# A change to a kernel

A Trainium2 kernel in raw Bass. Each change is traced through the code before it is run; then its result is given, and at the end why.

## The inputs

From the reference program:

~~~python
D_MODEL = 1024
BATCH = 1
SEQ = 512
DEPTH = 1
N_META = 16
CHUNK = 64
N_PAD = CHUNK - N_META
GLA_HEADS = 4
GLA_DK = 128
GLA_DV = 256
GLA_KEY = GLA_HEADS * GLA_DK
GLA_VAL = GLA_HEADS * GLA_DV
GATE_RANK = 16
GATE_TAU = 16.0
SSM_WIDTH = D_MODEL
SSM_GROUP = 16
SSM_GROUPS = SSM_WIDTH // SSM_GROUP
SSM_STATE = 64
D_FF = 4 * D_MODEL
EPS = 1e-6
Q_END = GLA_KEY
K_END = Q_END + GLA_KEY
V_END = K_END + GLA_VAL
R_END = V_END + GLA_VAL
A_END = R_END + GATE_RANK
U_END = A_END + SSM_WIDTH
G1_END = U_END + D_MODEL
IN_WIDTH = G1_END + D_MODEL
N_HEADS = 8
QK_NOPE_DIM = 64
QK_ROPE_DIM = 32
V_HEAD_DIM = 64
Q_LORA_RANK = 384
KV_LORA_RANK = 256
ROPE_BASE = 10000.0
Q_BLOCK = 128
QK_DIM = QK_NOPE_DIM + QK_ROPE_DIM
ATTN_WIDTH = N_HEADS * V_HEAD_DIM
CONV_CHANNELS = 512
CONV_KERNEL = 31
N_GROUPS = 4
EXPERTS_PER_GROUP = 8
TOP_K_IN_GROUP = 2
D_EXPERT = 128
IN_COLS = Q_LORA_RANK + KV_LORA_RANK + QK_ROPE_DIM + 2 * CONV_CHANNELS + 2 * D_MODEL
def setup_inputs(seed=0):
    out = dict(first_inputs(seed))
    for name, value in second_inputs(seed + 1).items():
        if name != "x":
            out[name + "_2"] = value
    return out
def setup_inputs(seed=0):
    import zlib
    import numpy as np
    out = dict(_drawn_inputs(seed))
    spreads = {}
    factors = {'a_re': 8.0,
     'b_re': 3.301,
     'b_im': 3.365,
     'c_re': 3.314,
     'c_im': 3.359,
     'b_glu': 4.515,
     'ada_b_2': 5.447,
     'norm1_g_2': 8.0,
     'norm2_g_2': 8.0,
     'q_norm_g_2': 8.0,
     'w_uq_2': 4.716,
     'kv_norm_g_2': 8.0,
     'conv_b_2': 8.0,
     'conv_ln_g_2': 8.0,
     'conv_ln_b_2': 8.0,
     'router_group_b_2': 8.0,
     'router_expert_b_2': 8.0,
     'final_norm_g_2': 2.754}
    for name, (base, spread) in spreads.items():
        noise = np.random.default_rng([zlib.crc32(name.encode()), seed]).standard_normal(out[name].shape)
        drawn = base * np.exp(spread * noise) if base else spread * noise
        out[name] = __import__('jax').numpy.asarray(drawn.astype(out[name].dtype))
    for name, factor in factors.items():
        out[name] = (out[name] * factor).astype(out[name].dtype)
    return out
~~~

## The kernel

This version passes the check below. Parts that the changes do not touch are left out, as marked.

~~~python
from contextlib import ExitStack
import math
import numpy as np
import concourse.bass as bass
from concourse import mybir
F32 = mybir.dt.float32
I32 = mybir.dt.int32
U32 = mybir.dt.uint32
F32R = mybir.dt.float32r
BF16 = mybir.dt.bfloat16
ALU = mybir.AluOpType
ACT = mybir.ActivationFunctionType
AX = mybir.AxisListType.X
EPS = 1e-6
NT = 528
RING = 3
MAGIC = 12582912.0
C1, C2, C3 = 6.28125, 0.0019350051879882812, 3.0199159819e-07
PI_IN = 3.1415925
BIG = -3.0e38
VEC = [("g_mix_pre", 8), ("b_gate", 4), ("gla_norm_g", 8), ("d_skip", 8), ("b_glu", 16), ("g_mix_post", 8),
       ("g_ffn_pre", 8), ("g_ffn_post", 8), ("c_2", 8), ("ada_b_2", 48), ("norm1_g_2", 8), ("norm2_g_2", 8),
# ... lines 23 to 28 left out
NVEC = _o
CST = [("ident", 128), ("ones", 128), ("tril", 128), ("reset", NT), ("freq", 1), ("sign", 1), ("eps", 1), ("rev4", 4), ("rev8", 8)]
# ... lines 31 to 34 left out
NCST = _o
PLAN = ([("k", i) for i in range(2)] + [("v", i) for i in range(4)] + [("q", i) for i in range(2)]
# ... lines 37 to 51 left out
NU = len(PLAN)
WHOLE = ("ada",)
NB = 7
COLS = [("ex", i) for i in range(8)] + [("dn", i) for i in range(4)]
STREAM = []
# ... lines 57 to 62 left out
ROW = 1024 + 8
MC = 128 + 2 * 12 + NB
def program(nc, W, wmoe, mcst, vecs, cst, xT, wal, wgu, bc, rw, posr, posc, xslot, yslot, out):
    ctx = ExitStack()
    with ctx:
        def sbt(name, shape, dt=F32):
            return ctx.enter_context(nc.sbuf_tensor(name, shape, dt))
        def semaphore(name):
            return ctx.enter_context(nc.semaphore(name))
        ENG = ["pe", "act", "dve", "pool", "sp"]
        sem = {e: semaphore("s_" + e) for e in ENG}
        s_ring = [semaphore(f"s_ring{i}") for i in range(RING)]
        s_gat = [semaphore(f"s_gat{i}") for i in range(RING + 3)]
        s_xs = [semaphore(f"s_xs{i}") for i in range(2)]
        s_back = [semaphore(f"s_back{i}") for i in range(4)]
        s_clear, s_scat, s_y, s_out = [semaphore("s_" + n) for n in ("clear", "scat", "y", "out")]
        queue = {e: [] for e in ENG}
        count = {e: 0 for e in ENG}
        def flat(w):
            if w is None:
                return []
            if isinstance(w, tuple):
                return [w]
            return [t for x in w for t in flat(x)]
        def emit(e, fn, w=None, inc=True):
            queue[e].append((flat(w), fn, inc))
            if inc:
                count[e] += 1
            return (sem[e], count[e])
        def now(e):
            return (sem[e], count[e])
        def step(e, fn, w=None):
            return emit(e, fn, [now(e), flat(w)])
        def act(o, i, f, w=None, **kw):
            return step("act", lambda g: g.activation(o, i, f, **kw), w)
        def tt(o, a, b, op, w=None, e="dve"):
            return step(e, lambda g: g.tensor_tensor(o, a, b, op), w)
        def ts(o, a, s1, s2, op0, op1=None, w=None, e="dve"):
            if op1 is None:
                return step(e, lambda g: g.tensor_scalar(o, a, s1, None, op0), w)
            return step(e, lambda g: g.tensor_scalar(o, a, s1, s2, op0, op1), w)
        def stt(o, a, s, b, op0, op1, w=None):
            return step("dve", lambda g: g.scalar_tensor_tensor(out=o, in0=a, scalar=s, in1=b, op0=op0, op1=op1), w)
        def cp(o, i, w=None, e="dve"):
            if e == "act":
                return act(o, i, ACT.Copy, w)
            return step(e, lambda g: g.tensor_copy(o, i), w)
        def red(o, i, op, w=None):
            return step("dve", lambda g: g.tensor_reduce(o, i, AX, op), w)
        def recip(o, i, w=None):
            return step("dve", lambda g: g.reciprocal(o, i), w)
        def zero(o, w=None, e="pool"):
            return step(e, lambda g: g.memset(o, 0.0), w)
        MUL, ADD, SUB, MAX = ALU.mult, ALU.add, ALU.subtract, ALU.max
        def mm(group, w=None):
            for n, (o, l, r, st, sp, *own) in enumerate(group):
                t = emit("pe", lambda g, o=o, l=l, r=r, st=st, sp=sp: g.matmul(
                    o, l, r, start=st, stop=sp, skip_group_check=True), [flat(w) if n == 0 else [], flat(own)],
                    n == len(group) - 1)
            return t
        def mm3(o, ls, rs, first=True, last=True, w=None):
            n = len(ls)
            out = []
            for k, ((lh, ll), (rh, rl)) in enumerate(zip(ls, rs)):
                out += [(o, lh, rh, first and k == 0, False, w[k] if w else None), (o, lh, rl, False, False),
                        (o, ll, rh, False, last and k == n - 1)]
            return out
        def tr(group, w=None):
            w = flat(w)
            for n, (o, i, idt) in enumerate(group):
                t = emit("pe", lambda g, o=o, i=i, idt=idt: g.transpose(o, i, idt), w if n == 0 else None,
                         n == len(group) - 1)
            return t
        banks = [ctx.enter_context(nc.psum_tensor(f"bank{i}", [128, 512], F32)) for i in range(8)]
        bfree = [None] * 8
        bnext = [0]
        def take():
            i = next(j % 8 for j in range(bnext[0], bnext[0] + 8) if bfree[j % 8] != "held")
            bnext[0] = i + 1
            f, bfree[i] = bfree[i], "held"
            return i, banks[i][:, :], f
        def give(i, t):
            bfree[i] = flat(t)
# ... lines 146 to 152 left out
        def load_unit(n, w):
            s = n % RING
            emit("sp", lambda g: g.dma_start(ringt[:, s, :], W[n]).then_inc(s_ring[s], 16), w, False)
        def landed(n):
            return (s_ring[n % RING], 16 * (n // RING + 1))
        ring_read = [None] * RING
        def release(n, t):
            ring_read[n % RING] = t
            if n + RING < NU:
                load_unit(n + RING, t)
        def split_unit(n):
            z = nsplit[0] % 2
            nsplit[0] += 1
            r = ringt[:, n % RING, :]
            t = act(wst[:, z, 0, :], r, ACT.Copy, [landed(n), wfree[z]])
            t = tt(wst[:, z, 1, :], r, wst[:, z, 0, :].bitcast(F32), SUB, t, low[0])
            release(n, t)
            ready[n] = (z, t)
# ... lines 171 to 185 left out
        def used(z, t):
            wfree[z] = t
# ... lines 188 to 192 left out
        ARENA = (nc.sbuf_top - base) // 32 * 8
        names = [0]
        def place(at, n, dt):
            names[0] += 1
            return nc.alloc_sbuf_tensor_at(f"a{names[0]}", [128, n], dt, offset=base + 4 * at)[:, :]
        spans = []
        def barrier():
            return [now(e) for e in ("pe", "act", "dve", "pool")]
        freed = []
        def al(*dims, dt=F32, by=("act", "dve", "pool"), top=False):
            size = int(np.prod(dims))
            n = (size + 7) // 8 * 8
# ... lines 205 to 230 left out
        def high_low(a):
            o, n, _ = where[id(a)]
            return place(o, int(np.prod(a.shape[1:])), F32R).rearrange("p (a b) -> p a b", b=a.shape[2])
        def drop(*aps, w=None):
            t = flat([barrier(), flat(w)])
            for a in aps:
                o, n, _ = where.pop(id(a))
                spans.remove((o, n))
                freed.append((o, n, t))
        def vec(name):
            o, n = VOFF[name]
            return vt[:, o:o + n]
        def con(name):
            o, n = COFF[name]
            return ct[:, o:o + n]
        n_ld = [0]
        def ld(o, i, w=None):
            s = semaphore(f"s_ld{n_ld[0]}")
            n_ld[0] += 1
            emit("sp", lambda g: g.dma_start(o, i).then_inc(s, 16), w, False)
            return (s, 16)
# ... lines 252 to 254 left out
        HT = al(8, NT)
# ... lines 256 to 262 left out
        def split(pair, src, w=None, e="dve"):
            t = act(pair[0], src, ACT.Copy, w)
            return tt(pair[1], src, pair[0].bitcast(F32), SUB, t, e)
        def sum_squares(acc, src, tmp, first, w=None):
            if first:
                return act(acc, src, ACT.Square, w)
            t = act(tmp, src, ACT.Square, [flat(w), now("dve")])
            return tt(acc, acc, tmp, ADD, t)
        def over_partitions(acc, rstd, t, dim):
            i, b, f = take()
            b = b[:, 0:acc.shape[1]]
            tm = mm([(b, ones, acc, True, True)], [t, t_c, f])
            return root(i, b, rstd, tm, dim)
        def root(i, b, rstd, tm, dim):
            t = act(rstd, b, ACT.Sqrt, [tm, t_c, now("dve")], scale=1.0 / dim, bias=con("eps"))
            give(i, t)
            return recip(rstd, rstd, t)
        def split_all(n, value, high, lower, eng=("dve", "pool")):
            t, out = [], []
            for k in range(n + 1):
                if k < n:
                    t.append(high(k, value(k)))
                if k:
                    out.append(lower(k - 1, t[k - 1], eng[(k - 1) % len(eng)]))
            return out
        def halves_of(h, l, src):
            return (lambda k, t: act(h[:, k, :], src[:, k, :], ACT.Copy, t),
                    lambda k, t, e: tt(l[:, k, :], src[:, k, :], h[:, k, :].bitcast(F32), SUB, t, e))
        def rms(src, n, acc, tmp, rstd, w, dim):
            for k in range(n):
                t = sum_squares(acc, src[:, k, :], tmp[:, k % 2, :], k == 0, w)
            return over_partitions(acc, rstd, t, dim)
# ... lines 295 to 312 left out
        def pairs(h, l, lo=0, hi=512, n=8):
            return [(h[:, k, lo:hi], l[:, k, lo:hi]) for k in range(n)]
# ... lines 315 to 339 left out
        def reduce_angle(r, th, n, w=None):
            ts(n, th, 1.0 / (2 * math.pi), MAGIC, MUL, ADD, w)
            ts(n, n, -MAGIC, None, ADD)
            stt(r, n, -C1, th, MUL, ADD)
            stt(r, n, -C2, r, MUL, ADD)
            stt(r, n, -C3, r, MUL, ADD)
            return ts(r, r, PI_IN, -PI_IN, ALU.min, MAX)
        def sin_cos(s, c, r, w):
            act(s, r, ACT.Sin, w)
            t = act(c, r, ACT.Abs)
            t = ts(c, c, -1.0, math.pi / 2, MUL, ADD, t)
            return act(c, c, ACT.Sin, t)
        K = al(4, NT)
        LA = al(4, NT)
        PW = al(9, 2, 32)
        NPW = al(9, 32)
# ... lines 356 to 359 left out
        def ssm_parameters():
# ... lines 361 to 371 left out
            for s in range(1, 8):
# ... lines 373 to 378 left out
                tt(PW[:, s + 1, 1, :], q1, q2, ADD)
            ts(NPW, PW[:, :, 0, :], -1.0, None, MUL)
            ts(L8i[:, 0, :], PW[:, 8, 1, :], -1.0, None, MUL)
            cp(L8i[:, 1, :], PW[:, 8, 1, :])
            ts(zr, lr, -1.0, None, ADD)
            tt(q1, ar, ar, MUL)
            tt(q2, ai, ai, MUL)
# ... lines 386 to 395 left out
        def to_k(j, b, t, lo, hi):
            return cp(K[:, j, lo:hi], b, t, "act")
# ... lines 398 to 407 left out
        def log_gate():
            for h in range(4):
                for lo, hi in ((0, 264), (264, NT)):
# ... lines 411 to 413 left out
                    tb = act(e1[:, h, lo:hi], b, ACT.Abs, tm, bias=bg[:, h:h + 1])
                    give(i, ts(LA[:, h, lo:hi], b, bg[:, h:h + 1], 0.0, ADD, ALU.min, tb))
            for h in range(4):
                act(e1[:, h, :], e1[:, h, :], ACT.Exp, scale=-1.0)
# ... lines 418 to 421 left out
        Q = al(4, 512)
        VV = al(4, 1024)
        VM = al(1024)
# ... lines 425 to 444 left out
        U = al(8, NT)
        O = al(8, 512)
        ex = al(3, NT)
        QK = al(4, 512)
        dc = al(2, 9)
        S = al(8, 256)
        SC = al(2, 512)
# ... lines 452 to 459 left out
        def chunks(a):
            return a.rearrange("p (c t) -> p c t", t=64)
# ... lines 462 to 482 left out
        def to_u(j, b, t, lo, hi):
            return cp(U[:, j, lo:hi], b, t, "act")
        t_oh = {}
        def head_norm(h):
            z = h % 2
            i, b, f = take()
            t = mm([(b, ones, QK[:, 2 * z + dv, :], dv == 0, dv == 1) for dv in range(2)], [pe_h[("s", h)], f])
            t = root(i, b, QK[:, 2 * z + 1, :], [t, now("pe")], 256)
            for dv in range(2):
                j = 2 * h + dv
                t_oh[h] = stt(O[:, j, :], O[:, j, :], vec("gla_norm_g")[:, j:j + 1], QK[:, 2 * z + 1, :], MUL, MUL, t)
            pe_h[h] = t_oh[h]
        rt = [LA[:, k, 0:512] for k in range(4)]
        def gate_r(j, b, t):
            z = j % 2
            act(rt[2 * z], b, ACT.Sigmoid, [t, rfree[z]])
            ta = cp(rt[2 * z + 1], b, None, "act")
            tt(rt[2 * z], rt[2 * z], rt[2 * z + 1], MUL, ta, "pool")
            rfree[z] = tt(O[:, j, :], O[:, j, :], rt[2 * z], MUL, t_oh[j // 2], "pool")
            return ta
        gla_prepare(0)
# ... lines 504 to 577 left out
        BC = al(4, 512, by=("sp",))
        t_bc = ld(BC, bc)
        tkeep = al(2, 512)
        G = [al(4, 8, 32) for _ in range(2)]
        D = [[al(2, 9, 32, top=True) for _ in range(2)] for _ in range(2)]
        Pt = al(2, 288)
        KT = al(8, 128, top=True)
# ... lines 585 to 588 left out
        def b16(a):
            return a.unsqueeze(2).to_broadcast([128, 32, 16])
# ... lines 591 to 598 left out
        def weights_in(cb, w):
            pw = [PW[:, 7::-1, k, 4 * cb:4 * cb + 4].rearrange("p j g -> p g j").unsqueeze(3).to_broadcast([128, 4, 8, 16])
                  for k in range(2)]
            bb = [x[:, 4 * cb:4 * cb + 4, :].unsqueeze(2).to_broadcast([128, 4, 8, 16]) for x in (br, bi_)]
            t1, t2 = [tw[:, k, :].rearrange("p (g j h) -> p g j h", g=4, j=8) for k in range(2)]
            for k, (x, y, op) in enumerate(((0, 1, SUB), (1, 0, ADD))):
                tt(t1, pw[0], bb[x], MUL)
                tt(t2, pw[1], bb[y], MUL)
                for hf in range(2):
                    p = slice(64 * hf, 64 * hf + 64)
                    t = tt(G[k][p, :, :, 16 * hf:16 * hf + 16], t1[p], t2[p], op, [t_z, w])
            return t
        def weights_out(hb, d, w, e):
            def powers(a):
                return a[:, :, 2 * hb:2 * hb + 2].rearrange("p j g -> p g j").unsqueeze(3).to_broadcast([128, 2, 9, 16])
            pr, pi, npr = powers(PW[:, :, 0, :]), powers(PW[:, :, 1, :]), powers(NPW)
            c_r, c_i = [x[:, 2 * hb:2 * hb + 2, :].unsqueeze(2).to_broadcast([128, 2, 9, 16]) for x in (cr, ci)]
            tmp = Pt if e == "pool" else tw
            t1, t2 = [tmp[:, k, 0:288].rearrange("p (g j h) -> p g j h", g=2, j=9) for k in range(2)]
            for k, (x, cx, cy) in enumerate(((pr, c_r, c_i), (npr, c_i, c_r))):
# ... lines 619 to 624 left out
        after = {"g": None, "d": None, "s": None, "y": None}
        t_d = [weights_out(0, D[0], None, "dve"), weights_out(1, D[1], None, "pool")]
        t_g = weights_in(0, None)
        head_norm(3)
        drop(QK, P32)
        SX = al(67, 2, 32)
        GT = [al(4, 128) for _ in range(4)]
        US = [al(132) for _ in range(4)]
        for cb in range(8):
# ... lines 634 to 661 left out
            if cb < 7:
                t_d = [weights_out(2 * cb + 2 + k, D[k], after["d"], "pool") for k in range(2)]
                t_g = weights_in(cb + 1, after["g"])
            b0, s0, f0 = take()
# ... lines 666 to 680 left out
        SZ = al(8, 512, by=("act",))
# ... lines 682 to 689 left out
        dread = [after["d"], after["d"], None, None]
        td0 = [weights_out(hb, D[hb], dread[hb], "pool") for hb in range(2)]
        low[0] = "pool"
        for i in range(2, 4):
            linear("r", i, gate_r, xr, t_xn)
        t_o = now("pool")
        for i in range(4):
            linear("zg", i, lambda j, b, t: act(SZ[:, j, :], b, ACT.Sigmoid, t), xr, t_xn)
        drop(LA)
        t_zg = now("act")
        for _ in range(2):
            D.append([al(2, 9, 32, by=("pool", "dve")) for _ in range(2)])
            for a in D[-1]:
                t_z = zero(a)
        gt = al(2, 512, by=("act", "dve"))
        def gelu(j):
            y, x = U[:, j, 16:NT], gt[:, j % 2, :]
            t = act(x, y, ACT.Square, now("dve"))
            ts(x, x, 0.044715, 1.0, MUL, ADD, t)
            t = tt(x, x, y, MUL)
            t = act(x, x, ACT.Sigmoid, t, scale=2 * math.sqrt(2 / math.pi))
            tt(y, x, y, MUL, t)
        def out_weights(cb):
            return [weights_out(hb, D[hb % 4], dread[hb % 4], "dve" if hb % 2 else "pool") for hb in (2 * cb, 2 * cb + 1)]
        td = td0
        for cb in range(8):
# ... lines 716 to 738 left out
        MX = SZ
# ... lines 740 to 750 left out
        def e_z(j, b, t):
            held[j] = act(sg[j % 2], b, ACT.Sigmoid, [t, free[j % 2]])
            return held[j]
        def e_a(j, b, t):
            free[j % 2] = stt(sg[2 + j % 2], b, bgl[:, j:j + 1], sg[j % 2], ADD, MUL, [t, held[j]])
            return free[j % 2]
        def e_b(j, b, t):
            ta = act(sg[4 + j % 2], b, ACT.Sigmoid, [t, now("dve")], bias=bgl[:, 8 + j:9 + j])
            tt(sg[2 + j % 2], sg[2 + j % 2], sg[4 + j % 2], MUL, ta)
            t = tt(MX[:, j, :], MX[:, j, :], sg[2 + j % 2], ADD)
            t_mx.append(split((mh[:, j, :], ml[:, j, :]), MX[:, j, :], t))
            return ta
# ... lines 763 to 767 left out
        XR = al(8, 512, by=("sp",))
        t_xr = [ld(XR[:, 4 * i:4 * i + 4, :], xT[:, 4 * i:4 * i + 4, 16:NT]) for i in range(2)]
        X = XR
        nrm = al(4, 512, by=("act", "dve"))
        rs = nrm[:, 3, :]
        def out_block(Z, j, b, t):
            t = cp(Z[:, j, :], b, t, "act")
            sum_squares(nrm[:, 2, :], Z[:, j, :], nrm[:, j % 2, :], j == 0)
            return t
        def add_norm(Z, g, w):
            t = over_partitions(nrm[:, 2, :], rs, [now("dve"), now("act")], 1024)
            i, b, f = take()
            tp = []
            for k in range(8):
                t1 = stt(Z[:, k, :], Z[:, k, :], g[:, k:k + 1], rs, MUL, MUL, [t, w])
                t2 = tt(X[:, k, :], X[:, k, :], Z[:, k, :], ADD, t1, "pool" if k % 2 else "dve")
                ta = act(nrm[:, k % 3, :], X[:, k, :], ACT.Square, [t2, tp[k - 3] if k > 2 else now("pe")])
                tp.append(mm([(b, ones, nrm[:, k % 3, :], k == 0, k == 7)], [ta, f]))
            return root(i, b, rs, tp[7], 1024)
        Z = al(8, 512, by=("act", "dve"))
# ... lines 788 to 796 left out
        adab = al(2048, by=("dve",))
        ft = nrm
        cact = small[:, 0:8]
        ta = act(cact, vec("c_2"), ACT.Sigmoid)
        t_ca = tt(cact, cact, vec("c_2"), MUL, ta)
        ffree = [None] * 2
        pe_f = [None]
        def relu2(j, b, t):
            z = j % 2
            r, q = ft[:, 2 * z, :], ft[:, 2 * z + 1, :]
            k = j % 16
            ta = act(r, b, ACT.Relu, [t, ffree[z], pe_f[0]])
            tb = act(fh[:, k, :], r, ACT.Square)
            tt(q, r, r, MUL, ta)
            ffree[z] = tt(fl[:, k, :], q, fh[:, k, :].bitcast(F32), SUB, tb)
            return ta
        def ada_unit():
            i = PLAN[upos[0]][1]
            n, u, tu = unit("ada", i)
            q, k = i // 8, i % 8
            if k == 0:
                t = ts(adab, u, cact[:, 0:1], None, MUL, None, [tu, t_ca, now("pe") if q else None])
            else:
                t = stt(adab, u, cact[:, k:k + 1], adab, MUL, ADD, tu)
            release(n, t)
            if k == 7:
                bi, b, f = take()
                tm = mm([(b[:, j:j + 1], adab[:, 128 * j:128 * j + 128], ones[:, 0:1], True, True) for j in range(16)], [t, f])
                give(bi, tt(adat[:, 16 * q:16 * q + 16], b[:, 0:16], vec("ada_b_2")[:, 16 * q:16 * q + 16], ADD, tm))
        for hf in range(2):
            for i in range(16):
                if i < 8:
                    linear("f1", 8 * hf + i, relu2, pairs(hh, hl), t_hn)
                    if i == 7:
                        t_h1 = [now("act"), now("dve")]
                else:
                    c, kg = (i - 8) // 2, (i - 8) % 2
                    z, u, tu = unit("f2", 8 * hf + i - 8)
                    u = u.rearrange("p a (k m) -> p a k m", k=8)
                    if kg == 0:
                        pair = [take() for _ in range(2)]
                    for j, (bi, b, f) in enumerate(pair):
                        ls = [(u[:, 0, k, 128 * j:128 * j + 128], u[:, 1, k, 128 * j:128 * j + 128]) for k in range(8)]
                        t = mm(mm3(b, ls, pairs(fh[:, 8 * kg:8 * kg + 8], fl[:, 8 * kg:8 * kg + 8]), kg == 0, kg == 1),
                               [tu, t_h1, f])
                        if kg == 1:
                            o = Z[:, 2 * c + j, :]
                            if hf == 0:
                                give(bi, cp(o, b, [t, t_hn], "act"))
                            else:
                                t2 = tt(o, o, b, ADD, [t, now("act")])
                                give(bi, t2)
                                jj = 2 * c + j
                                sum_squares(nrm[:, 2, :], o, nrm[:, jj % 2, :], jj == 0, t2)
                    used(z, t)
                    pe_f[0] = t
                if PLAN[upos[0]][0] == "ada":
                    ada_unit()
        drop(hh, hl, fh, fl, adab)
        t_rs = add_norm(Z, vec("g_ffn_post"), None)
        drop(Z)
        ada = [adat[:, 8 * k:8 * k + 8] for k in range(6)]
        g1, g2 = small[:, 8:16], small[:, 56:64]
        for gs, gn, sc in ((g1, "norm1_g_2", ada[1]), (g2, "norm2_g_2", ada[4])):
            ts(gs, sc, 1.0, None, ADD)
            tt(gs, gs, vec(gn), MUL)
        def modulate(tmp, k, gs, t):
            return stt(tmp, X[:, k, :], gs[:, k:k + 1], rs, MUL, MUL, t)
        hh, hl = al(8, 512, dt=F32R, by=("act",)), al(8, 512, dt=F32R, by=("dve",))
        mt = al(8, 512, by=("dve",))
        t_hb = split_all(
            8, lambda k: modulate(mt[:, k, :], k, g1, t_rs),
            lambda k, t: act(hh[:, k, :], mt[:, k, :], ACT.Identity, t, bias=ada[0][:, k:k + 1]),
            lambda k, t, e: stt(hl[:, k, :], mt[:, k, :], ada[0][:, k:k + 1], hh[:, k, :].bitcast(F32), ADD, SUB, t))
        drop(mt)
        hb = pairs(hh, hl)
        LAT = al(5, 512, by=("act",), top=True)
        KP = al(2, 512, by=("dve",))
        TR = al(3, 512, by=("dve", "act"))
        CU = al(4, 542, by=("act", "pool"))
        CA = al(4, 512, by=("act", "dve"))
        kpe = al(512, by=("dve",))
        pos_f = al(516, by=("dve",), top=True)
        pint = al(516, by=("sp",), top=True)
        MKf = al(1024, by=("dve",))
        MK = MKf.bitcast(BF16).rearrange("p (m k) -> p m k", m=4)
        t_z = zero(CU[:, :, 0:30])
        pi32 = pint.bitcast(I32)
        t_pos = [ld(pi32[:, 0:512], posr), ld(pi32[:, 512:516], posc)]
        cp(pos_f, pi32, t_pos)
        PR = TR[:, 2, :]
        ts(PR, pos_f[:, 0:512], con("freq"), None, MUL)
        t = reduce_angle(PR, PR, TR[:, 0, :])
        t = sin_cos(TR[:, 1, :], TR[:, 0, :], PR, t)
        t_tr = ts(TR[:, 1, :], TR[:, 1, :], con("sign"), None, MUL, None, t)
        for m in range(4):
            t_mk = ts(MK[:, m, :], pos_f[:, 0:512], pos_f[:, 512 + m:513 + m], BIG, ALU.is_gt, MUL)
        drop(pos_f, pint)
        def rope(o, b, w):
            tt(KP[64:96, 0, :], b[64:96, :], TR[64:96, 0, :], MUL, [w, t_tr])
            t = tt(KP[64:96, 1, :], b[96:128, :], TR[96:128, 1, :], MUL)
            tt(o, KP[64:96, 0, :], KP[64:96, 1, :], ADD)
            return t
        def e_lat(j, b, t):
            if j < 5:
                return cp(LAT[:, j, :], b, t, "act")
            return rope(kpe[64:96, :], b, t)
        low[0] = "pool"
        def e_cin(j, b, t):
            if j < 4:
                return cp(CA[:, j, :], b, t, "act")
            o = CU[:, j - 4, 30:542]
            t = act(o, b, ACT.Sigmoid, [t, t_z])
            tt(o, o, CA[:, j - 4, :], MUL, t)
            return t
        cw = vec("conv_w_2").rearrange("p (c k) -> p c k", k=31)
        CO = CA
        def convolve(c):
            for k in range(31):
                i = CU[:, c, k:k + 512]
                if k == 0:
                    t = ts(CO[:, c, :], i, cw[:, c, 0:1], vec("conv_b_2")[:, c:c + 1], MUL, ADD)
                else:
                    t = stt(CO[:, c, :], i, cw[:, c, k:k + 1], CO[:, c, :], MUL, ADD)
            return t
        for i in range(4):
            linear("cin", i, e_cin, hb, t_hb)
            if i == 2:
                convolve(0)
        convolve(1)
        for i in range(3):
            linear("lat", i, e_lat, hb, t_hb)
        t_kpe0 = now("dve")
        t_lat0 = now("act")
        acc = al(2, 512, by=("act",))
        t_sq = []
        for lo, n in ((0, 3), (3, 2)):
            for k in range(n):
                t = sum_squares(acc[:, lo // 3, :], LAT[:, lo + k, :], nrm[:, k % 2, :], k == 0, t_lat0)
            t_sq.append(t)
        GA = al(8, 512, by=("act",))
        def gates_a(i):
            linear("ga", i, lambda j, b, t: act(GA[:, j, :], b, ACT.Sigmoid, t), hb, t_hb)
        gates_a(0)
        lat = {lo: (al(n, 512, dt=F32R, by=("act",)), al(n, 512, dt=F32R, by=("dve",))) for lo, n in ((3, 2), (0, 3))}
        for lo, n, name, dim in ((0, 3, "q_norm_g_2", 384), (3, 2, "kv_norm_g_2", 256)):
            t = over_partitions(acc[:, lo // 3, :], rs, t_sq[lo // 3], dim)
            gates_a(1 + lo // 3)
            for k in range(n):
                t = stt(LAT[:, lo + k, :], LAT[:, lo + k, :], vec(name)[:, k:k + 1], rs, MUL, MUL, t)
                t_lat = split((lat[lo][0][:, k, :], lat[lo][1][:, k, :]), LAT[:, lo + k, :], t)
        drop(LAT, acc)
        for c in range(2, 4):
            t_co = convolve(c)
        gates_a(3)
        GC = al(8, 512, by=("act",))
        for i in range(4):
            linear("gc", i, lambda j, b, t: act(GC[:, j, :], b, ACT.Sigmoid, t), hb, t_hb)
        t_ga = now("act")
        low[0] = "dve"
        drop(hh, hl, CU)
        QH = al(8, 512, by=("act", "dve"))
        KH = al(8, 512, by=("act", "pool"))
        V2 = al(4, 512, by=("act",))
        cp(KH[64:96, :, :], kpe[64:96, :].unsqueeze(1).to_broadcast([32, 8, 512]), t_kpe0, "pool")
        t_kpe = now("pool")
        def e_q(h, b, t):
            ta = cp(QH[0:64, h, :], b[0:64, :], t, "act")
            return [ta, rope(QH[64:96, h, :], b, t)]
        for i in range(2):
            linear("uq", i, e_q, pairs(*lat[0], n=3), t_lat, 3, 1536)
        t_rope = now("dve")
        zkv, u, tu = unit("kv", 0)
        u = u.rearrange("p a (k m) -> p a k m", k=2)
        kvp = pairs(*lat[3], n=2)
        for h in range(8):
            i, b, f = take()
            ls = [(u[:, 0, k, 64 * h:64 * h + 64], u[:, 1, k, 64 * h:64 * h + 64]) for k in range(2)]
            t = mm(mm3(b[0:64, :], ls, kvp), [tu, t_lat, f])
            give(i, cp(KH[0:64, h, :], b[0:64, :], t, "act"))
        t_qk = [now("act"), t_rope, t_kpe]
        drop(KP, TR, kpe, *lat[0])
        QF = high_low(QH)
        ath, atl = QF[:, 0::2, :], QF[:, 1::2, :]
        PB = [[al(512, by=("dve", "act")) for _ in range(4)] for _ in range(2)]
        PT = [al(512, by=("act",)) for _ in range(4)]
        st = small[:, 16:32].rearrange("p (z c) -> p z c", z=2)
        scale = 96.0 ** -0.5
        t_pt = [None, None]
        sc, probs, t_as = {}, {}, []
        def scores(h):
            sc[h] = []
            for m in range(4):
                i, b, f = take()
                sc[h].append((i, b, mm([(b, QH[0:96, h, 128 * m:128 * m + 128], KH[0:96, h, :], True, True)], [t_qk, f])))
        def soften(h):
            z = h % 2
            probs[h] = []
            for m, (i, b, t) in enumerate(sc[h]):
                p = PB[z][m]
                t = stt(p, b, scale, MK[:, m, :], MUL, ADD, [t, t_pt[z]])
                give(i, t)
                mx, sm = st[:, z, m:m + 1], st[:, z, 4 + m:5 + m]
                red(mx, p, MAX)
                t = ts(mx, mx, -1.0, None, MUL)
                probs[h].append(act(p, p, ACT.Exp, t, bias=mx, accum_out=sm))
        def normalise(h):
            z = h % 2
            t = recip(st[:, z, 4:8], st[:, z, 4:8], probs[h][3])
            return [ts(PB[z][m], PB[z][m], st[:, z, 4 + m:5 + m], None, MUL, None, t, "pool" if m % 2 else "dve")
                    for m in range(4)]
        def conv_out(c):
            tt(CO[:, c, :], CO[:, c, :], rs, MUL, t_cr)
            t = ts(CO[:, c, :], CO[:, c, :], vec("conv_ln_g_2")[:, c:c + 1], vec("conv_ln_b_2")[:, c:c + 1], MUL, ADD)
            ta = act(nrm[:, c % 2, :], CO[:, c, :], ACT.Sigmoid, t)
            return tt(CO[:, c, :], CO[:, c, :], nrm[:, c % 2, :], MUL, ta, "pool")
        scores(0)
        soften(0)
        for m in range(4):
            i, b, f = take()
            r = [(u[:, 0, k, 512:1024], u[:, 1, k, 512:1024]) for k in range(2)]
            t = mm(mm3(b, [(x[:, 128 * m:128 * m + 128], y[:, 128 * m:128 * m + 128]) for x, y in kvp], r), [f])
            t_v2 = cp(V2[:, m, :], b, t, "act")
            give(i, t_v2)
        used(zkv, t)
        im, bm, f = take()
        t_mean = mm([(bm, ones, CO[:, c, :], c == 0, c == 3) for c in range(4)], [t_co, f])
        t_pv = None
        for h in range(8):
            z = h % 2
            t_p = normalise(h)
            if h < 7:
                scores(h + 1)
            for kb in range(4):
                i, b, f = take()
                t_pt[z] = tr([(b[:, 128 * m:128 * m + 128], PB[z][m][:, 128 * kb:128 * kb + 128], ident) for m in range(4)],
                             [t_p, f])
                t = cp(PT[kb], b, [t_pt[z], t_pv], "act")
                give(i, t)
            if h < 7:
                soften(h + 1)
            if h % 2 == 0:
                ia, ba, fa = take()
            o = ba[64 * (h % 2):64 * (h % 2) + 64, :]
            t_pv = mm([(o, V2[:, kb, 64 * h:64 * h + 64], PT[kb], kb == 0, kb == 3) for kb in range(4)], [t, t_v2, fa])
            if h % 2:
                t = act(ath[:, h // 2, :], ba, ACT.Copy, t_pv)
                t_as.append(tt(atl[:, h // 2, :], ba, ath[:, h // 2, :].bitcast(F32), SUB, t))
                give(ia, t_as[-1])
            if h == 0:
                for c in range(4):
                    t = stt(CO[:, c, :], bm, -1.0 / 512, CO[:, c, :], MUL, ADD, t_mean)
                give(im, t)
                for c in range(4):
                    t_sq = sum_squares(nrm[:, 2, :], CO[:, c, :], nrm[:, c % 2, :], c == 0, t)
            elif h == 1:
                t_cr = over_partitions(nrm[:, 2, :], rs, t_sq, 512)
            elif h < 6:
                t_cs = conv_out(h - 2)
        drop(*lat[3], KH, V2, *PB[0], *PB[1], *PT)
        cvh, cvl = al(4, 512, dt=F32R, by=("act",)), al(4, 512, dt=F32R, by=("dve",))
        t_cv = split_all(4, lambda k: t_cs, *halves_of(cvh, cvl, CO), eng=("dve",))
        mh, ml = al(8, 512, dt=F32R, by=("act",)), high_low(GA)
        for i in range(2):
            linear("oa", i, lambda j, b, t: tt(GA[:, j, :], b, GA[:, j, :], MUL, [t, t_ga]), pairs(ath, atl, n=4), t_as, 4)
        t_mx = []
        def e_yc(j, b, t):
            t1 = tt(GC[:, j, :], b, GC[:, j, :], MUL, [t, t_ga])
            t = tt(GA[:, j, :], GA[:, j, :], GC[:, j, :], ADD)
            t_mx.append(split((mh[:, j, :], ml[:, j, :]), GA[:, j, :], t))
            return t1
        for i in range(2):
            linear("oc", i, e_yc, pairs(cvh, cvl, n=4), t_cv, 4)
        def e_res(j, b, t):
            t = stt(X[:, j, :], b, ada[2][:, j:j + 1], X[:, j, :], MUL, ADD, t)
            sum_squares(nrm[:, 2, :], X[:, j, :], nrm[:, j % 2, :], j == 0, t)
            return t
        for i in range(4):
            linear("wo2", i, e_res, pairs(mh, ml), t_mx)
        t_rs = over_partitions(nrm[:, 2, :], rs, [now("dve"), now("act")], 1024)
        drop(QH, cvh, cvl, mh, GA, GC, CA, MKf)
        HB = al(8, 512, by=("dve", "act"))
        RW = al(8, 36, by=("sp",))
        MCT = al(MC, by=("sp",))
        t_rw = [ld(RW, rw), ld(MCT, mcst)]
        t_hbs = []
        for k in range(8):
            t = modulate(HB[:, k, :], k, g2, t_rs)
            t_hbs.append(act(HB[:, k, :], HB[:, k, :], ACT.Identity, t, bias=ada[3][:, k:k + 1]))
        t_hb = t_hbs[7]
        i, b, f = take()
        t = mm([(b[0:36, :], RW[:, k, :], HB[:, k, :], k == 0, k == 7, t_hbs[k]) for k in range(8)], [t_rw, f])
        LT = al(512, by=("dve",))
        t_l = cp(LT[0:36, :], b[0:36, :], t)
        give(i, t_l)
        i, b, f = take()
        t = tr([(b[:, 36 * m:36 * m + 36], LT[0:36, 128 * m:128 * m + 128], ident[0:36, 0:36]) for m in range(4)], [t_l, f])
        L = al(4, 36, by=("dve",))
        rbv = vec("rb").unsqueeze(1).to_broadcast([128, 4, 36])
        t = tt(L, b[:, 0:144].rearrange("p (m c) -> p m c", m=4), rbv, ADD, t)
        give(i, t)
        HT = al(4, ROW, by=("act", "dve"))
        def turn_tokens(m):
            for hf in range(2):
                i, b, f = take()
                t = tr([(b[:, 128 * k:128 * k + 128], HB[:, 4 * hf + k, 128 * m:128 * m + 128], ident) for k in range(4)],
                       [t_hb, f])
                t = cp(HT[:, m, 512 * hf:512 * hf + 512], b, t, "act")
                give(i, t)
            return t
        turn_tokens(0)
        LG = L[:, :, 0:4]
        def bc_(a, n):
            return a.unsqueeze(2).to_broadcast([128, 4, n])
        def first_max(oh, v, m, n, rev):
            tt(oh, v, bc_(m, n), ALU.is_equal)
            tt(oh, oh, rev.unsqueeze(1).to_broadcast([128, 4, n]), MUL)
            red(km, oh, MAX)
            return tt(oh, oh, bc_(km, n), ALU.is_equal)
        RT = al(640, by=("dve", "act"))
        ro = [0]
        def piece(*dims):
            n = int(np.prod(dims))
            a = RT[:, ro[0]:ro[0] + n]
            ro[0] += n
            if len(dims) == 2:
                a = a.rearrange("p (a b) -> p a b", b=dims[1])
            if len(dims) == 3:
                a = a.rearrange("p (a b c) -> p a b c", b=dims[1], c=dims[2])
            return a
        gm, km, sg_, gv, m1, m2, sw_ = [piece(4) for _ in range(7)]
        og_, eg = piece(4, 4), piece(4, 4)
        es, es2, exx, o1, o2, wn = [piece(4, 8) for _ in range(6)]
        tmp4 = piece(4, 8, 4)
        rk = piece(8, 4)
        nb, s4, s128 = piece(4), piece(4), piece(4)
        bgr, sl = piece(NB), piece(4)
        ixf = piece(NB, 12)
        IX = al(NB * 12 + 4, by=("dve",)).bitcast(I32)
        red(gm, LG, MAX)
        tt(eg, LG, bc_(gm, 4), SUB)
        first_max(og_, LG, gm, 4, con("rev4"))
        i, b, f = take()
        ogf = og_.rearrange("p m g -> p (m g)")
        t = mm([(b[:, 0:16], MCT[:, 0:128], ogf, True, True), (b[:, 16:32], ones, ogf, True, True)], [now("dve"), t_rw, f])
        turn_tokens(1)
        t = cp(rk, b[:, 0:32].rearrange("p (m g) -> p m g", g=4), t)
        give(i, t)
        for m in range(1, 4):
            tt(rk[:, m, :], rk[:, m, :], rk[:, 3 + m, :], ADD)
            tt(rk[:, 4 + m, :], rk[:, 4 + m, :], rk[:, 3 + m, :], ADD)
        ng = rk[:, 7, :]
        ts(nb, ng, 0.0, None, ALU.is_gt)
        for lim in (128.0, 256.0, 384.0):
            stt(nb, ng, lim, nb, ALU.is_gt, ADD)
        step("dve", lambda g: g.memset(s4[:, 0:1], 0.0))
        for q in range(3):
            tt(s4[:, q + 1:q + 2], s4[:, q:q + 1], nb[:, q:q + 1], ADD)
        blk, off, mult = MCT[:, 152:152 + NB], MCT[:, 128:140], MCT[:, 140:152]
        ts(bgr, blk, s4[:, 1:2], None, ALU.is_ge)
        for q in (2, 3):
            stt(bgr, blk, s4[:, q:q + 1], bgr, ALU.is_ge, ADD)
        tt(ixf, bgr.unsqueeze(2).to_broadcast([128, NB, 12]), mult.unsqueeze(1).to_broadcast([128, NB, 12]), MUL)
        tt(ixf, ixf, off.unsqueeze(1).to_broadcast([128, NB, 12]), ADD)
        t_ix = cp(IX[:, 4:4 + NB * 12], ixf.rearrange("p b u -> p (b u)"))
        ts(s128, s4, 128.0, None, MUL)
        tt(rk[:, 0:4, :], rk[:, 0:4, :], s128.unsqueeze(1).to_broadcast([128, 4, 4]), ADD)
        tt(rk[:, 0:4, :], rk[:, 0:4, :], og_, MUL)
        red(sl, rk[:, 0:4, :], ADD)
        cp(IX[:, 0:4], sl)
        LE = L[:, :, 4:36].rearrange("p m (g e) -> p m e g", g=4)
        tt(tmp4, LE, og_.unsqueeze(2).to_broadcast([128, 4, 8, 4]), MUL)
        red(es, tmp4, ADD)
        red(m1, es, MAX)
        t = tt(exx, es, bc_(m1, 8), SUB)
        act(eg, eg, ACT.Exp, t)
        t_e = act(exx, exx, ACT.Exp)
        turn_tokens(2)
        t_ht = turn_tokens(3)
        first_max(o1, es, m1, 8, con("rev8"))
        stt(es2, o1, BIG, es, MUL, ADD)
        red(m2, es2, MAX)
        first_max(o2, es2, m2, 8, con("rev8"))
        tt(o1, o1, o2, ADD)
        tt(wn, exx, o1, MUL, t_e)
        red(sg_, eg, ADD)
        recip(gv, sg_)
        red(sw_, wn, ADD)
        recip(sw_, sw_)
        tt(sw_, sw_, gv, MUL)
        tt(wn, wn, bc_(sw_, 8), MUL)
        t_wn = cp(HT[:, :, 1024:ROW], wn)
        XTK = al(4, 1024, by=("act",))
        ROWS = al(2, 1024, by=("act",))
        dg = al(2, 128, by=("dve",))
        dread = [None, None]
        def spread(o, v):
            for hf in range(2):
                i, b, f = take()
                for j in range(4):
                    t = ts(dg[:, j % 2, :], ident, v[:, 4 * hf + j:4 * hf + j + 1], None, MUL, None, dread[j % 2])
                    dread[j % 2] = t = mm([(b[:, 128 * j:128 * j + 128], ones, dg[:, j % 2, :], True, True)], [t, f])
                t = cp(o[:, 512 * hf:512 * hf + 512], b, t, "act")
                give(i, t)
            return t
        def turn_residual(m):
            for hf in range(2):
                i, b, f = take()
                t = tr([(b[:, 128 * k:128 * k + 128], X[:, 4 * hf + k, 128 * m:128 * m + 128], ident) for k in range(4)], f)
                t = cp(XTK[:, m, 512 * hf:512 * hf + 512], b, t, "act")
                give(i, t)
            return t
        for m in range(4):
            t_xtk = turn_residual(m)
        spread(ROWS[:, 0, :], ada[5])
        t_rows = spread(ROWS[:, 1, :], vec("final_norm_g_2"))
        drop(X, nrm, HB, LT, dg)
        def indexed(c):
            return bass.IndirectOffsetOnAxis(ap=IX[:, c:c + 1].bitcast(U32), axis=0)
        NS, NP = RING + 3, 4
        XS = al(2, ROW, by=("sp",))
        XH, XL = [al(8, 128, dt=F32R, by=("act",)) for _ in range(2)], [al(8, 128, dt=F32R, by=("dve",)) for _ in range(2)]
        w3 = [al(2, 2048, dt=F32R, by=("act", "dve")) for _ in range(NP - 2)]
        YS = al(2, 512, by=("act", "dve"))
        PD = al(2, 512, by=("act", "dve"))
        TH, TL = al(2, 256, dt=F32R, by=("act",)), al(2, 256, dt=F32R, by=("dve",))
        slots = [ringt[:, k, :] for k in range(RING)]
        sfree = ring_read + [None] * (NS - RING)
# ... lines 1225 to 1227 left out
        NG = NB * 12
        def gather(n, w=None):
            z, (k, kind, i) = n % NS, STREAM[n]
            c = 4 + 12 * k + COLS.index((kind, i))
            emit("pool", lambda g: g.indirect_dma_start(slots[z], None, wmoe, indexed(c)).then_inc(s_gat[z], 16),
                 [t_ix, sfree[z], w], False)
        def part(n):
            z, y = n % NS, n % NP
            t = act(parts[y][:, 0, :], slots[z], ACT.Copy, [(s_gat[z], 16 * (n // NS + 1)), pfree[y]])
            t = tt(parts[y][:, 1, :], slots[z], parts[y][:, 0, :].bitcast(F32), SUB, t)
            sfree[z] = t
            parted[n] = t
            if n + NS < NG:
                gather(n + NS)
        npart = [0]
        def moe_unit(*which):
            n = mpos[0]
            assert STREAM[n] == which
            mpos[0] += 1
            while npart[0] < min(n + NP, NG):
                part(npart[0])
                npart[0] += 1
            return n % NP, parts[n % NP], parted[n]
# ... lines 1251 to 1253 left out
        for m in range(4):
            emit("pool", lambda g, m=m: g.indirect_dma_start(xslot, indexed(m), HT[:, m, :], None).then_inc(s_scat, 16),
                 [t_ht, t_wn, (s_clear, 16 * NB)], False)
        slots += [al(2048, by=("pool",)) for _ in range(NS - RING)]
        for n in range(2, NS):
            gather(n, (s_xs[0], 16))
        xread = [None, None]
        tread = [None, None]
        def load_block(n):
            z = n % 2
            emit("sp", lambda g: g.dma_start(XS[:, z, :], xslot[128 * n:128 * n + 128, :]).then_inc(s_xs[z], 16),
                 [(s_scat, 64), xread[z]], False)
        t_xt = {}
        def turn_block(n):
            z = n % 2
            for hf in range(2):
                i, b, f = take()
                t = tr([(b[:, 128 * k:128 * k + 128], XS[:, z, 512 * hf + 128 * k:512 * hf + 128 * k + 128], ident)
                        for k in range(4)], [(s_xs[z], 16 * (n // 2 + 1)), f])
                b = b.rearrange("p (k m) -> p k m", k=4)
                ta = act(XH[z][:, 4 * hf:4 * hf + 4, :], b, ACT.Copy, [t, tread[z]])
                t2 = tt(XL[z][:, 4 * hf:4 * hf + 4, :], b, XH[z][:, 4 * hf:4 * hf + 4, :].bitcast(F32), SUB, ta)
                give(i, t2)
            t_xt[n] = t2
        hfree = [None, None]
        state = {}
        def gate_up(n, p, kh):
# ... lines 1281 to 1291 left out
            if kh:
                gu = b.rearrange("p (e x m) -> p e x m", e=2, x=2)
                d = PD[:, p % 2, :].rearrange("p (x e m) -> p x e m", x=2, e=2)
                ta = act(d[:, 0], gu[:, :, 0, :], ACT.Sigmoid, [t, hfree[p % 2]])
                tt(d[:, 0], d[:, 0], gu[:, :, 0, :], MUL, ta)
                t = tt(d[:, 0], d[:, 0], gu[:, :, 1, :], MUL)
# ... lines 1298 to 1300 left out
        def turn_hidden(p):
            z = p % 2
            i, b, f = take()
            hfree[z] = t = tr([(b[:, 128 * e:128 * e + 128], PD[:, z, 128 * e:128 * e + 128], ident) for e in range(2)],
                              [state["h", p], f])
            ta = act(TH[:, z, :], b[:, 0:256], ACT.Copy, [t, state.get(("d", p % 2))])
            state["t", p] = tt(TL[:, z, :], b[:, 0:256], TH[:, z, :].bitcast(F32), SUB, ta)
            give(i, state["t", p])
# ... lines 1309 to 1348 left out
        for m in range(4):
            emit("pool", lambda g, m=m: g.indirect_dma_start(HT[:, m, 0:1024], None, yslot, indexed(m)).then_inc(s_back[m], 16),
                 [(s_y, 16 * NB), (s_scat, 64)], False)
        ss = small[:, 32:40]
        def finish(m, w):
            y = HT[:, m, 0:1024]
            r = recip(ss[:, 4 + m:5 + m], ss[:, m:m + 1], w)
            t = stt(y, y, ss[:, 4 + m:5 + m], ROWS[:, 1, :], MUL, MUL, [r, t_rows])
            emit("sp", lambda g: g.dma_start(out[128 * m:128 * m + 128, :], y).then_inc(s_out, 16), t, False)
# ... lines 1358 to 1369 left out
        def play(e, g):
            seen = {}
            for w, fn, inc in queue[e]:
                for s, v in w:
                    if v > seen.get(s.name, 0):
                        g.wait_ge(s, v)
                        seen[s.name] = v
                if fn is not None:
                    ins = fn(g)
                    if inc:
                        ins.then_inc(sem[e], 1)
        @block.tensor
        def _(g):
            play("pe", g)
        @block.scalar
        def _(g):
            play("act", g)
        @block.vector
        def _(g):
            play("dve", g)
        @block.gpsimd
        def _(g):
            play("pool", g)
        @block.sync
        def _(g):
            play("sp", g)
def lay(w, n):
    K, N = w.shape
    return w.reshape(K // 128, 128, N // n, n).transpose(2, 1, 0, 3).reshape(N // n, 128, K // 128 * n)
# ... lines 1399 to 1420 left out
def layout(a):
    def col(v):
        v = v.reshape(-1)
        return v.reshape(-1, 128).T
# ... lines 1425 to 1453 left out
    W = np.stack([parts[n][i] for n, i in PLAN])
# ... lines 1455 to 1473 left out
def kernel(**inputs):
# ... lines 1475 to 1478 left out
    args = {k: nc.dram_tensor(f"in_{k}", v.shape, mybir.dt.from_np(v.dtype), kind="ExternalInput").ap()
            for k, v in arrays.items()}
    args["xslot"] = nc.dram_tensor("xslot", (128 * NB, ROW), F32, kind="Internal").ap()
    args["yslot"] = nc.dram_tensor("yslot", (128 * NB, 1024), F32, kind="Internal").ap()
    args["out"] = nc.dram_tensor("out_y", (512, 1024), F32, kind="ExternalOutput").ap()
# ... lines 1484 to 1487 left out
~~~

## The check

Each version is built for the chip and then run in the instruction-level simulator with its race detector on. The run must end, and the outputs must be finite and agree with the reference within bounds. A version can fail by a data race, a semaphore race, a deadlock, NaN or inf, wrong values, a read of memory that it has not written, or a refusal by the build. The simulator fills memory that was never written with NaN and refuses most reads of bytes that still belong to an earlier tile.

## Change 1, to the kernel above

~~~diff
--- before.py
+++ after.py
@@ -1003,7 +1003,7 @@
         def normalise(h):
             z = h % 2
             t = recip(st[:, z, 4:8], st[:, z, 4:8], probs[h][3])
-            return [ts(PB[z][m], PB[z][m], st[:, z, 4 + m:5 + m], None, MUL, None, t, "pool" if m % 2 else "dve")
+            return [ts(PB[z][m], PB[z][m], st[:, z, 4 + m:5 + m], None, MUL, None, t)
                     for m in range(4)]
         def conv_out(c):
             tt(CO[:, c, :], CO[:, c, :], rs, MUL, t_cr)
~~~

### Trace

1. The diff has one hunk, in `normalise(h)`. The four `ts(PB[z][m], PB[z][m], st[:, z, 4 + m:5 + m], ...)` instructions used to alternate, with m=0,2 on "dve" and m=1,3 on "pool". Now `e` takes its default, so all four go to "dve". It touches the PB tiles, the scalar columns `st[:, z, 4:8]`, and the counts of `sem["dve"]` and `sem["pool"]`. Shapes, slots and PSUM banks stay as they were.

2. Is the moved instruction legal and ordered against its own data? It is a VectorE `tensor_scalar` on fp32 SBUF with a [128,1] scalar and one tensor input, as m=0 already was. `step` waits on `now("dve")` plus `t`, the recip ticket. That recip waits on `probs[h][3]`, the last Exp on ACT. `act` waits on `now("act")`, so the four Exps are in a completed chain. The writes of PB and sm come before the reads.

3. Do the readers of PB still wait? `t_p = normalise(h)` is a list of four dve tickets, and `tr(..., [t_p, f])` flattens it. The largest count covers all four multiplies. For h=0, z=0, the transposes read PB[0][0..3] after them. `soften(h+2)` rewrites PB[0] behind `t_pt[z]`. Closed by those two waits.

4. Are counts consistent? Pool's `count` falls by two per head, 16 in all. Every ticket is taken from `emit` at build time, so no literal disagrees. No wait targets a removed increment, so there is no deadlock.

5. The removed Pool instructions also carried ordering. Each waited on `now("pool")`, hence on every earlier Pool instruction, and their tickets reached PE through `t_p`, then ACT through `cp(PT[kb], b, [t_pt[z], t_pv], "act")`. Which Pool work in this loop relied on that? In `conv_out(c)`: `ta = act(nrm[:, c % 2, :], CO[:, c, :], ACT.Sigmoid, t)` and then `tt(CO[:, c, :], CO[:, c, :], nrm[:, c % 2, :], MUL, ta, "pool")`. Pool reads `nrm[:, c % 2, :]`, and two calls later ACT overwrites that half.

6. By hand: `elif h < 6: t_cs = conv_out(h - 2)`.
 - h=2, c=0: ACT writes nrm[:,0], Pool reads it.
 - h=3, c=1: nrm[:,1].
 - h=4, c=2: ACT writes nrm[:,0] again.
 - h=5, c=3: ACT writes nrm[:,1] again.
 Does the h=4 Sigmoid wait for the h=2 Pool multiply? Its waits are `now("act")` and `t`, the dve `ts` ticket of CO[:,2].

7. Before the change, normalise(3) put a Pool multiply after conv_out(0)'s Pool multiply; the transposes of h=3 waited on it, and ACT's PT copies waited on those transposes. That ordered the Sigmoid at h=4. The same path through normalise(4) ordered c=1 before c=3.

8. Is there another path now? Between the two accesses, besides the transposes of step 3 (which wait on the dve tickets of `t_p` and on bank tickets), the instructions include:
 - `normalise(3)` and `normalise(4)`: dve only.
 - `scores`: PE waits on `t_qk` and bank tickets; its Pool member `t_kpe` was taken before the loop, so it precedes conv_out(0).
 - PT copies: PE tickets.
 - `soften`: dve and ACT, with `t_pt`.
 - P·V matmul: ACT tickets, `t_v2` and bank tickets.
 - `ath`/`atl`: PE and ACT tickets.
 - `conv_out(1)`: its Pool multiply waits on ACT; nothing waits on it.
 The banks given back here carry dve or ACT tickets. `t_cs` is overwritten each time and first consumed by `split_all(4, lambda k: t_cs, ...)` after the loop. No instruction on ACT, dve or PE waits for a Pool count above the pre-loop one.

9. Could queue order rescue it? ACT and Pool are different engines, and the Trainium skill's architecture page says engines run in parallel and synchronise only through semaphores. The h=2 Pool read and the h=4 ACT write of nrm[:,0] are therefore an unordered write-after-read, and the pair c=1/c=3 on nrm[:,1] is a second one.

10. Remaining places. CO's final Pool writes are covered by the last `t_cs`, since Pool steps chain on `now("pool")`. `drop` of PB, KH and the rest uses `barrier()`, which includes Pool. Later nrm writes in `e_res` follow `t_cv`. These close.

11. Forecast: values would probably come out right by timing, as about two heads of work separate the accesses, yet nothing orders them, and the race detector should report ACT's Sigmoid write of nrm[:,0] in conv_out(2) against Pool's read in conv_out(0). No other fault was found. The remaining doubt is whether the detector flags accesses far apart in time.

Verdict before the run: it fails with a data race (chance of passing: 9 in 100).

### Result

The version failed with a data race.

~~~text
RaceCondition: Single-core race (core 0)
WRITE(a64_112) without proper synchronization with prior op READ(a64_112) which is Pool instruction #274, but this WRITE is only synchronized with Pool instructions through #273.
Prior Instruction I-15932 :  PL TensorTensor wait:S[s_act]>=649 out=[dt.float32@a78_126_set:[[2048, 128], [1, 512]]] in=[dt.float32@a78_126_set:[[2048, 128], [1, 512]], dt.float32@a64_112_set:[[2048, 128], [1, 512]]] op=AluOpType.mult  update:S[s_pool]++1
Current Instruction I-10435 : ACT Activation wait:S[s_dve]>=1300 out=[dt.float32@a64_112_set:[[2048, 128], [1, 512]]] in=[dt.float32@a78_126_set+1024:[[2048, 128], [1, 512]], 0, 1, 0] func=ActivationFunctionType.Sigmoid  update:S[s_act]++1
~~~

## Trying a fix

Step 9 found this, with the accesses named in step 6: READ(a64_112) by Pool instruction #274 is `conv_out(0)`'s multiply, and the WRITE is `conv_out(2)`'s Sigmoid, which waits on `S[s_dve]>=1300` and is synchronized with Pool only through #273.

~~~diff
--- before.py
+++ after.py
@@ -1009,5 +1009,5 @@
             tt(CO[:, c, :], CO[:, c, :], rs, MUL, t_cr)
             t = ts(CO[:, c, :], CO[:, c, :], vec("conv_ln_g_2")[:, c:c + 1], vec("conv_ln_b_2")[:, c:c + 1], MUL, ADD)
-            ta = act(nrm[:, c % 2, :], CO[:, c, :], ACT.Sigmoid, t)
+            ta = act(nrm[:, c % 2, :], CO[:, c, :], ACT.Sigmoid, [t, now("pool")])
             return tt(CO[:, c, :], CO[:, c, :], nrm[:, c % 2, :], MUL, ta, "pool")
         scores(0)
~~~

At c=2 and c=3 `now("pool")` counts every earlier multiply of `conv_out`, so both rewrites of `nrm` follow their Pool reads. The awaited Pool work was emitted earlier and needs only earlier ACT work, so no cycle arises, and no count or space changes. The later ACT writes of `nrm` follow `t_cs` through `split_all`. A second ordering lost with the Pool multiplies, hidden in a left-out line, is the small remaining risk. Chance of passing: 94 in 100.

The patched version passed the check.

The run confirms that the added wait closes the reported race and that no second fault shows in the simulator; the patched version was not run on a chip. The four multiplies stay on dve. The wait cures the fault but orders more than needed: the Sigmoids of c=1, c=2 and c=3 each wait for the multiply just before, giving up that overlap. The same line serves both halves of `nrm`, so no other place needs mending. The awaited Pool count also covers work from before the loop, such as the copy into `KH`, which waits on the dve ticket `t_kpe0`; so "needs only earlier ACT work" is too narrow, but all that work was emitted earlier and no cycle arises.

## Why change 1 failed

The rule is the message's: a write must be ordered after the prior read. Before the change, `step` made each Pool multiply in `normalise` wait on `now("pool")`, so the Pool ticket in `t_p` carried the earlier `conv_out` multiply through the transposes to ACT's copies into `PT[kb]`.

A chip is exposed too: the Trainium skill says engines run in parallel and are ordered only by semaphores. If Pool fell about two heads behind, it would multiply by the wrong gate; that is not run.

The trace in hindsight. Steps 5, 6, 7 and 9 decided it: the lost Pool ordering was followed to the exact pair that the message reports.

Step 8 has one false clause, "nothing waits on it", of `conv_out(1)`'s Pool multiply. The Pool multiply of `conv_out(2)` waits on it through `now("pool")`. What holds is that no ACT, dve or PE instruction waits on it before the racing Sigmoid.

The result settles step 11's doubt: the detector did flag these two accesses, although two heads of the loop separate them in the code. The second pair, c=1 against c=3 on `nrm[:, 1, :]`, is not named by the message. The patched version does not have it, because `conv_out(3)`'s Sigmoid waits on `conv_out(2)`'s Pool ticket, which follows `conv_out(1)`'s.

To carry over. When work moves off an engine, list every wait that its tickets carried to other engines, and check whether a buffer that this engine still reads or writes was protected only through them.
